# Two-layer transformer trunk: banded attention, sink attention, mLSTM, gated feed-forward

A Trainium2 kernel in Tile, and a series of changes to it. Each change is traced through the code, then its result is given.

Every dense product splits its operands into a high and a low F32R part and accumulates three matmuls per 128-row block into one PSUM bank, which ScalarE or VectorE then evacuates. Planned raw weights are loaded by DMA into `s4` slots of the `big` pool, split into `wh` and `wl` or, for `w_up`, into `wf` tiles, and consumed in the order of `plan_all`. The first `dense` call of each layer carries an `after` argument that finishes the second half of the layer input `h` and, in layer 0, the scales `self.r`, the bias tables and the release of `x`. Python generators passed to `mix` interleave projections, attention units and side work when the kernel is built; semaphores are generated, and a tile waits at its first write until a slot of its tag is free. PSUM is divided by tag: six `a` banks and two `d` banks.

## The inputs

The reference program's inputs, by name, type and shape:

~~~text
x: float32 [1, 1024, 1024]
p: float32 [2, 1, 1024, 256]
rel_bias: float32 [32, 10]
attn_norm: float32 [2, 1024]
w_in: float32 [2, 1024, 3224]
qk_conv: float32 [2, 5, 768]
gate_bias: float32 [2, 24]
sink_logits: float32 [2, 4]
mlstm_norm: float32 [2, 384]
w_out: float32 [2, 1024, 1024]
ffn_norm: float32 [2, 1024]
w_up: float32 [2, 1024, 5632]
w_down: float32 [2, 2816, 1024]
ple_proj: float32 [2, 256, 1024]
ple_gate: float32 [2, 1024, 1024]
final_norm: float32 [1024]
~~~

## The kernel

This version passes the check below. Parts that the changes do not touch are left out, as marked.

~~~python
import math
from contextlib import ExitStack
import numpy as np
import concourse.bass as bass
import concourse.tile as tile
from concourse import bacc as _bacc
from concourse import mybir
from concourse._compat import with_exitstack
from concourse.bass_utils import run_bass_kernel_spmd
from concourse.masks import make_identity
F32 = mybir.dt.float32
F32R = mybir.dt.float32r
AF = mybir.ActivationFunctionType
OP = mybir.AluOpType
AX = mybir.AxisListType
PSUM = bass.MemoryType.PSUM
DRAM = bass.MemoryType.DRAM
P = 128
S = 1024
D = 1024
DEPTH = 2
HD = 64
HA, HB, HC = 6, 4, 6
DFF = 2816
NFF = DFF // P
PLE = 256
NB = 32
EPS = 1e-6
NEG = -1e30
KT = D // P
NCH = S // P
GROUPS = ((64, 1, 1), (64, 4, 1), (128, 8, 2), (128, 1, 1))
FFN_CHUNKS = (8, 6, 6, 2)
NHEAD = 2
TAGS = {'psc': 'a', 'ppt': 'a', 'po': 'a', 'pk': 'a', 'pl': 'a', 'pss': 'a', 'psi': 'a', 'pso': 'a', 'pgc': 'a', 'pvt': 'a', 'pn': 'a', 'pyt': 'a', 'pv': 'a', 'pd': 'a', 'pe': 'a', 'a': 6}
NLATE = 2
NIN = 26
def ap_of(base, dims, offset):
    return bass.AP(base.tensor, base.offset + offset, dims)
def mix(*streams):
    live = [[0.0, i, g, rate] for i, (g, rate) in enumerate(streams)]
    now = 0.0
    while live:
        for s in sorted(live, key=lambda e: e[:2]):
            try:
                cost = next(s[2])
            except StopIteration:
                live.remove(s)
                break
            if cost is not None:
                now = max(now, s[0])
                s[0] += cost * s[3]
                break
            s[0] = max(s[0], now)
        else:
            raise RuntimeError("every stream waits for another")
def drain(g):
    for _ in g:
        pass
class Trunk:
    def __init__(self, ctx, tc, t):
        self.tc, self.nc, self.t = tc, tc.nc, t
        self.pinned = False
        self.tags = None
        ent = ctx.enter_context
        self.const = ent(tc.tile_pool(name="const", bufs=1))
        self.big = ent(tc.tile_pool(name="big", bufs=16))
        self.rhs = ent(tc.tile_pool(name="rhs", bufs=32))
        self.sm = ent(tc.tile_pool(name="sm", bufs=2))
        self.dram = ent(tc.tile_pool(name="dram", bufs=1, space=DRAM))
        self.att = None
        self.n = 0
        self.jobs = []
        self.njob = 0
        self.idma = 0
        self.isplit = 0
        self.wslot = self.slot
        self.beside = False
        self.weng = None
        self.spare = []
        self.ahead = 1
        self.raw = {}
        self.hl = {}
    def nm(self, s):
        self.n += 1
        return f"{s}{self.n}"
    def slot(self, s, dt=F32):
        return self.big.tile([P, S], dt, tag="s4", name=self.nm(s))
    def aslot(self, s, dt=F32):
        return self.att.tile([P, S], dt, tag="a4", name=self.nm(s), bufs=7)
    def half(self, s, dt=F32):
        return self.sm.tile([P, 512], dt, tag="s2", name=self.nm(s), bufs=10)
    def bank(self, s, tag="a"):
        if tag == "a" and self.tags:
            tag = self.tags.get(s, "s")
        return self.ps.tile([P, 512], F32, tag=tag, name=self.nm(s), bufs=(self.tags or {}).get(tag, 6 if tag == "a" else 2))
    def pairs(self, n, s, pool=None):
        pool = pool or self.rhs
        return [[tuple(pool.tile([P, 512], F32R, tag="hl", name=self.nm(s)) for _ in range(2)) for _ in range(2)]
                for _ in range(n)]
    def split(self, pair, src, cs=slice(0, 512), eng=None):
        nc = self.nc
        hi, lo = pair
        self.pin(nc.scalar.copy(hi[:, cs], src))
        self.pin((eng or nc.vector).tensor_tensor(lo[:, cs], src, hi.bitcast(F32)[:, cs], OP.subtract))
    def pin(self, ins):
        if self.pinned:
            self.tc.keep_in_program_order(ins)
    def plan(self, shape, *srcs):
        self.jobs.append((shape, srcs))
    def load(self, j):
        nc = self.nc
        while self.idma < len(self.jobs):
            shape, srcs = self.jobs[self.idma]
            if self.idma > j + (self.ahead if len(srcs) == 1 else 1):
                break
            n = math.prod(shape)
            ws = []
            for src in srcs:
                w = self.slot("wr")
                dst = w[:, :n]
                if len(shape) == 2:
                    dst = dst.rearrange("p (f c) -> p f c", f=shape[0])
                nc.sync.dma_start(dst, src)
                ws.append(w)
            self.raw[self.idma] = ws, n
            self.idma += 1
    def fetch(self, j, further=1):
        self.load(j)
        while self.isplit < len(self.jobs) and self.isplit <= j + further:
            if len(self.jobs[self.isplit][1]) > 1:
                break
            (w,), n = self.raw.pop(self.isplit)
            hl = self.wslot("wh", F32R), self.wslot("wl", F32R)
            self.split(hl, w[:, :n], slice(0, n), self.weng)
            self.hl[self.isplit] = hl
            self.isplit += 1
    def factors(self, j, skip=0):
        nc = self.nc
        self.load(j)
        (a, b), _ = self.raw.pop(j)
        self.isplit = j + 1
        ops = self.hl[j] = []
        lo, hi = slice(0, 512), slice(512, 1024)
        def put(src):
            w = self.slot("wf", F32R)
            ops.append((w[:, lo], w[:, hi]))
            self.split(ops[-1], src)
        for cs in (lo, hi)[skip:]:
            put(a[:, cs])
            yield
        s1, s2 = (self.fs.tile([P, 512], F32, tag="s", name=self.nm("s")) for _ in range(2))
        nc.gpsimd.tensor_tensor(s1, b[:, lo], b[:, hi], OP.add)
        nc.gpsimd.tensor_tensor(s2, s1, a[:, lo], OP.subtract)
        put(s2)
        yield
        put(s1)
        yield
        nc.gpsimd.tensor_tensor(s2, a[:, hi], s2, OP.subtract)
        put(s2)
        yield
        nc.gpsimd.tensor_tensor(s1, a[:, lo], b[:, lo], OP.subtract)
        put(s1)
        yield
        put(b[:, hi])
    def take(self, further=1):
        j = self.njob
        self.njob += 1
        self.fetch(j, further)
        return self.hl.pop(j)
    def product(self, hl, rhs, hf, ps, c0=0):
        nc = self.nc
        hi, lo = hl
        n = len(rhs)
        for k, r in enumerate(rhs):
            rh, rl = r[hf]
            ks = slice(c0 + k * P, c0 + k * P + P)
            nc.tensor.matmul(ps, hi[:, ks], rh, start=k == 0, stop=False)
            nc.tensor.matmul(ps, hi[:, ks], rl, start=False, stop=False)
            nc.tensor.matmul(ps, lo[:, ks], rh, start=False, stop=k == n - 1)
            if k < n - 1:
                yield 650.0
    def dense(self, rhs, halves, *evacs, after=(), tag="d"):
        hls = [self.take(int(e is evacs[-1] and len(evacs) == 1)) for e in evacs]
        steps, late = iter(after), []
        for hf in halves:
            for i, evac in enumerate(evacs):
                ps = self.bank("pd", "a" if after and (hf or i > 1) else tag)
                yield from self.product(hls[i], rhs, hf, ps)
                late.append((evac, hf, slice(hf * 512, hf * 512 + 512), ps))
                for step in next(steps, ()):
                    step()
                if not self.r or self.r[hf]:
                    for e, *args in late:
                        e(*args)
                    late.clear()
                yield 650.0
    def setup(self):
        nc, t, c = self.nc, self.t, self.const
        self.ident = c.tile([P, P], F32, name="ident")
        make_identity(nc, self.ident)
        one = self.half("one")[:, 0:P]
        nc.vector.memset(one, 1.0)
        self.ones = c.tile([P, P], F32R, name="ones")
        nc.vector.tensor_copy(self.ones, one)
        self.eps = c.tile([P, 1], F32, name="eps")
        nc.vector.memset(self.eps, EPS)
    def settings(self):
        nc, t, c = self.nc, self.t, self.const
        self.convw = c.tile([P, DEPTH, 6, 5], F32, name="convw")
        nc.sync.dma_start(self.convw, t["convw"])
        self.mnorm = c.tile([P, DEPTH, 3], F32, name="mnorm")
        nc.sync.dma_start(self.mnorm, t["mnorm"])
        nc.vector.tensor_scalar(self.mnorm, self.mnorm, 0.5, None, OP.mult)
        self.gbias = c.tile([64, DEPTH, 2], F32, name="gbias")
        nc.sync.dma_start(self.gbias, t["gbias"])
        self.sink = c.tile([P, DEPTH * HB], F32, name="sink")
        nc.sync.dma_start(self.sink, ap_of(t["sink"], [[0, P], [1, DEPTH * HB]], 0))
        self.nsink = c.tile([P, DEPTH * HB], F32, name="nsink")
        nc.vector.tensor_scalar(self.nsink, self.sink, -1.0, None, OP.mult)
    def tables(self):
        nc, t = self.nc, self.t
        n = 4 * (HA + HB)
        self.vecd = self.dram.tile([4, HA + HB, 512], F32, name="vecd")
        self.vrep = self.dram.tile([4, HA + HB, P, 512], F32, name="vrep")
        tb = self.att.tile([P, 3, 512], F32, tag="va", name=self.nm("tb"), bufs=2)
        rb, oh, mk = (tb[:, i] for i in range(3))
        tr = self.aslot("tr", F32R)
        ohr, rbr = tr[:, 0:512], tr[:, 512:]
        nc.sync.dma_start(oh, t["onehot"])
        nc.gpsimd.memset(rb[:, :n], 0.0)
        for g in range(4):
            nc.sync.dma_start(rb[g * NB : g * NB + NB, g * (HA + HB) : (g + 1) * (HA + HB)], t["rel_bias"])
        nc.sync.dma_start(mk[:n], t["bandmask"])
        nc.gpsimd.tensor_copy(ohr, oh)
        nc.vector.tensor_copy(rbr[:, :n], rb[:, :n])
        nc.vector.tensor_tensor(rbr[:, n : 2 * n], rb[:, :n], rbr[:, :n].bitcast(F32), OP.subtract)
        ps = self.bank("pv")
        for i in range(2):
            nc.tensor.matmul(ps[:n], rbr[:, i * n : i * n + n], ohr, start=i == 0, stop=i == 1)
        nc.vector.tensor_tensor(mk[:n], ps[:n], mk[:n], OP.add)
        nc.sync.dma_start(self.vecd.rearrange("g h c -> (g h) c"), mk[:n])
    def copies(self):
        nc = self.nc
        for g in range(4):
            h0, nh = (HA, HB) if g == 3 else (0, HA)
            nc.sync.dma_start(self.vrep[g, h0 : h0 + nh], ap_of(self.vecd, [[512, nh], [0, P], [1, 512]], (g * (HA + HB) + h0) * 512))
    def scratch(self):
        self.xd = self.dram.tile([KT, P, S], F32, name="xd")
        self.ud = self.dram.tile([3, S, HA * 66], F32, name="ud")
        self.yd = self.dram.tile([S, (HA + HC) * HD], F32, name="yd")
        self.sgd = self.dram.tile([3, P, S], F32, name="sgd")
        self.gd = self.dram.tile([NFF, P, S], F32, name="gd")
        self.md = self.dram.tile([64, S], F32, name="md")
        self.ad = self.dram.tile([64, NCH], F32, name="ad")
    def toeplitz(self, dst, g, h0, nh, width, shift, rows):
        src = ap_of(self.vrep, [[511, rows], [P * 512, nh], [1, width]], (g * (HA + HB) + h0) * P * 512 + shift)
        self.nc.sync.dma_start(dst, src)
    def squares(self, acc, xs, k):
        nc = self.nc
        a = acc[k % 2]
        if k < 2:
            nc.scalar.activation(a, xs, AF.Square)
        else:
            sq = self.half("sq")
            nc.scalar.activation(sq, xs, AF.Square)
            (nc.gpsimd if k in (2, 4) else nc.vector).tensor_tensor(a, a, sq, OP.add)
    def rsqrt(self, r, v, t, scale):
        nc = self.nc
        nc.scalar.activation(r, v, AF.Ln, scale=scale, bias=self.eps)
        nc.vector.tensor_scalar(t, v, -0.5 * scale, -0.5 * EPS, OP.mult, OP.add)
        nc.scalar.activation(r, r, AF.Exp, scale=-0.5)
        nc.vector.tensor_tensor(t, t, r, OP.mult)
        nc.vector.tensor_tensor(t, t, r, OP.mult)
        nc.vector.scalar_tensor_tensor(r, t, 1.5, r, OP.add, OP.mult)
    def logs(self):
        self.tc.keep_in_program_order(self.nc.scalar.preload_act_table_set("natural_log_exp_and_others"))
    def rstd(self, acc):
        nc = self.nc
        ps = self.bank("pn")
        for i, a in enumerate(acc):
            hl = self.half("ah", F32R), self.half("al", F32R)
            self.split(hl, a)
            nc.tensor.matmul(ps, self.ones, hl[0], start=i == 0, stop=False)
            nc.tensor.matmul(ps, self.ones, hl[1], start=False, stop=i == 1)
        r, t = self.half("rs"), self.half("rt")
        self.rsqrt(r, ps, t, 1.0 / D)
        return r
    def normalise(self, x, gi, acc, h, hf):
        return lambda: self.normed(x, gi, self.rstd(acc), h, hf)
    def normed(self, x, gi, r, h, hf):
        nc = self.nc
        cs = slice(hf * 512, hf * 512 + 512)
        for k in range(KT):
            y = self.half("ny")
            h[k][hf] = tuple(self.rhs.tile([P, 512], F32R, tag="hl", name=self.nm("h")) for _ in range(2))
# ... lines 297 to 301 left out
            else:
                nc.vector.tensor_tensor(lo, y, hi.bitcast(F32), OP.subtract)
    def ev_copy(self, dst, scale=None):
        nc = self.nc
        def f(hf, cs, ps):
            if self.r and self.beside:
                nc.scalar.copy(dst[:, cs], ps)
                nc.gpsimd.tensor_tensor(dst[:, cs], dst[:, cs], self.r[hf], OP.mult)
            elif self.r:
                nc.vector.scalar_tensor_tensor(dst[:, cs], ps, scale or 1.0, self.r[hf], OP.mult, OP.mult)
            elif scale is None:
                nc.scalar.copy(dst[:, cs], ps)
            else:
                nc.scalar.activation(dst[:, cs], ps, AF.Copy, scale=scale)
        return f
    def ev_parts(self, n, tls):
        def f(hf, cs, ps):
            s = 0.125 if n == "q" else 1.0
            if self.r:
                y = self.spare.pop() if self.spare else self.half("qk")
                self.nc.vector.scalar_tensor_tensor(y, ps, s, self.r[hf], OP.mult, OP.mult)
                ps, s = y, 1.0
            self.parts(n, tls, cs, ps, s)
        return f
# ... lines 326 to 339 left out
    def tokens(self, tl, g, T):
        if g == 0:
            return tl[:, T * P : T * P + P]
        if g == 1:
            return tl.rearrange("p (n r) -> p r n", r=4)[:, T // 2, (T % 2) * P : (T % 2) * P + P]
        return tl.rearrange("p (n r) -> p r n", r=8)[:, T, :]
    def values(self, vt, g, dst):
        nc = self.nc
        for i in range(2):
            ps = self.bank("pvt")
            for j in range(4):
                nc.tensor.transpose(ps[:, j * P : j * P + P], self.tokens(vt, g, 4 * i + j), self.ident)
            src = ps.rearrange("p (t h d) -> p t h d", t=4, h=2)
            if i:
                nc.scalar.copy(dst[:, 4:8, :, 0:64], src)
            else:
                nc.vector.tensor_copy(dst[:, 0:4, :, 0:64], src)
    def pipe(self, units, stages, lag):
        n = len(units)
        for i in range(n + lag[-1]):
            for s in range(len(stages) - 1, -1, -1):
                u = i - lag[s]
                if 0 <= u < n:
                    r = stages[s](units[u])
                    while r is None:
                        yield None
                        r = stages[s](units[u])
                    yield r
    def group_a(self, z):
# ... lines 369 to 371 left out
        def begin(p):
            va = self.att.tile([P, 3, NCH, 2, 65], F32, tag="va", name=self.nm("va"), bufs=2)
# ... lines 374 to 386 left out
        def bias(p, g, T, e):
            b0, b1 = st["b", p]
            if g == 0:
                return b0[:, 512 + e * P : 640 + e * P] if T == 7 else b0[:, e * 256 : e * 256 + 256]
            if g == 1:
                o = e * 384 + (0 if T % 2 else P)
                return b1[:, o : o + 256]
            return b0[:, 768 + e * P : 896 + e * P]
        def score(u):
# ... lines 396 to 403 left out
            us = self.sm.tile([P, 2, 66], F32, tag="us", name=self.nm("us"), bufs=6)
# ... lines 405 to 432 left out
        def flip(u):
            pr, wide, us = st[u]
            pt = self.bank("ppt")
            n = 2 * wide
            for b in range(n // P):
                nc.tensor.transpose(pt[:, b * P : b * P + P], pr[:, b * P : b * P + P], self.ident)
            pT = self.half("pT")
            nc.scalar.copy(pT[:, :wide], pt[:, :wide])
            nc.vector.tensor_copy(pT[:, wide:n], pt[:, wide:n])
            st[u] = (pT, wide, us)
            return 109.0 * (n // P)
# ... lines 444 to 476 left out
    def combine_a(self):
        nc = self.nc
        def join(T, w, u):
            nc.vector.reciprocal(w[:, 3], u[:, :, 64])
            y = self.half("ya")
            nc.vector.tensor_tensor(y[:, :384].rearrange("p (h d) -> p h d", d=HD), u[:, :, 0:64],
                                    w[:, 3].unsqueeze(2).broadcast_to([P, HA, HD]), OP.mult)
            nc.sync.dma_start(self.yd[T * P : T * P + P, 0:384], y[:, :384])
        last = None
        for T in range(NCH):
# ... lines 487 to 492 left out
            w = self.sm.tile([P, 4, HA], F32, tag="w3", name=self.nm("w3"))
# ... lines 494 to 508 left out
    def group_b(self, li, z, yT):
# ... lines 510 to 512 left out
        def begin():
            n = NCH * 2 * 65
            tile = self.att.tile([P, 3 * n], F32, tag="va", name=self.nm("va"), bufs=2)
# ... lines 516 to 520 left out
            more = self.att.tile([P, 3, S], F32R, tag="va", name=self.nm("qk"), bufs=2)
# ... lines 522 to 532 left out
        def span(T):
            t0 = max(T - 1, 0)
            return t0, min(T + 2, NCH) - t0
        def score(u):
# ... lines 537 to 541 left out
            if h == 0:
                st["m", T] = self.sm.tile([P, HB], F32, tag="mb", name=self.nm("mb"), bufs=4)
# ... lines 544 to 610 left out
        yield from self.pipe(units, (score, flip, weigh, turn), (0, 2, 4, 7))
    def turn(self, li, yT):
        nc = self.nc
        for i in range(2):
# ... lines 615 to 648 left out
    def gates(self, li, ig, fg):
        nc = self.nc
        R = 64
# ... lines 652 to 669 left out
            def v(x):
                return x[rr] if st == 1 else x[rr, ::-1]
# ... lines 672 to 674 left out
        ex = self.sm.tile([64, 3, NCH], F32, tag="gex", name=self.nm("gex"), bufs=1)
# ... lines 676 to 697 left out
        self.cols = self.sm.tile([P, NCH, 4, 2, HC], F32, tag="cols", name=self.nm("cols"), bufs=1)
# ... lines 699 to 707 left out
        self.alt = self.sm.tile([P, 2, 3, NCH], F32, tag="alt", name=self.nm("alt"), bufs=1)
# ... lines 709 to 711 left out
    def group_c(self, li, va, q, k):
        nc = self.nc
        cols = self.cols
        self.rc = self.sm.tile([P, NCH, HC], F32, tag="rc", name=self.nm("rc"), bufs=1)
        st = self.att.tile([P, NCH, 3, 2, 65], F32, tag="va", name=self.nm("cst"), bufs=2)
        nc.gpsimd.memset(st[:, 0, :, 0], 0.0)
        nc.gpsimd.memset(st[:, NCH - 1, :, 1], 0.0)
        def local(c, d):
            pk = self.bank("pk")
            for f in range(3):
                nc.tensor.transpose(pk[:, f * P : f * P + P], k[f][:, c * P : c * P + P], self.ident)
            ke = self.half("ke")
            nc.vector.tensor_tensor(ke[:, :384].rearrange("p (h d) -> p h d", d=HD), pk[:, :384].rearrange("p (h d) -> p h d", d=HD),
                                    cols[:, c, 1, d].unsqueeze(2).broadcast_to([P, HC, HD]), OP.mult)
            return ke
# ... lines 727 to 787 left out
        def weigh(c):
# ... lines 789 to 794 left out
            den = self.sm.tile([P, HC, 2], F32, tag="den", name=self.nm("den"))
# ... lines 796 to 809 left out
        yield from self.pipe(list(range(NCH)), (decay, score, weigh), (0, 1, 2))
        self.logs()
        rc, rt = (a[:, : NCH * HC].rearrange("p (c h) -> p c h", c=NCH) for a in (self.half("rc"), self.half("rt")))
        self.rsqrt(rc, self.rc, rt, 1.0 / HD)
        self.rc = rc
    def plan_all(self):
        t = self.t
        for li in range(DEPTH):
            for f in range(NIN):
                self.plan((S,), t["w_in"][li, f])
            for f in range(KT):
                self.plan((768,), t["w_out"][li, f, :, 0:768])
            for i in range(2):
                self.plan((4, 256), t["w_out"][li, 4 * i : 4 * i + 4, :, 768:1024].rearrange("f p c -> p f c"))
            for f in range(NFF):
                self.plan((S,), t["w_up"][li, f], t["w_up"][li, NFF + f])
            f0 = 0
            for n in FFN_CHUNKS:
                c0, c1 = f0 * P, (f0 + n) * P
                if n > 2:
                    for o in range(KT):
                        self.plan((n * P,), t["w_down"][li, o, :, c0:c1])
                else:
                    for i in range(2):
                        self.plan((4, 256), t["w_down"][li, 4 * i : 4 * i + 4, :, c0:c1].rearrange("f p c -> p f c"))
                f0 += n
            for _ in range(2):
                for f in range(KT):
                    self.plan((S,), t["ple_gate"][li, f])
    def mixers(self, li, h, after, yT, x):
        nc = self.nc
        hs = (0, 1)
        z = {}
        def plain(*names, new=self.slot, after=()):
            evs, tls = [], {}
            for n in names:
                if n[0] in ("q", "k") and len(n) == 2 and n != "kb":
                    tls[n] = [new("z", F32R) for _ in range(3 if n[0] == "q" else 2)]
                    evs.append(self.ev_parts(n[0], tls[n]))
                else:
                    tls[n] = new("z")
                    evs.append(self.ev_copy(tls[n], 0.125 if n[0] == "q" else None))
            yield from self.dense(h, hs, *evs, after=after)
            z.update(tls)
        if self.r:
            spare = self.att.tile([P, 4, 512], F32, tag="va", name=self.nm("qk"), bufs=2)
            self.spare = [spare[:, i] for i in range(4)]
        drain(plain(("v", 0), ("q", 0), ("k", 0), new=self.aslot, after=after))
        def project():
            ig, fg = self.slot("ig"), self.slot("fg")
            def evg(hf, cs, ps):
                for dst, p0 in ((ig, 0), (fg, 64)):
                    if self.r:
                        nc.vector.tensor_tensor(dst[0:64, cs], ps[p0 : p0 + 64], self.r[hf][p0 : p0 + 64], OP.mult)
                    else:
                        nc.scalar.copy(dst[0:64, cs], ps[p0 : p0 + 64])
            yield from self.dense(h, hs, evg)
            z["gates"] = (ig, fg)
            del ig, fg
            for p in (1, 2):
                for n in "vqk":
                    yield from plain((n, p), new=self.aslot if p == 2 and n != "v" else self.slot)
            while ("q", 2) in z and ("v", 2) in z:
                yield None
            vc = self.att.tile([P, 3, NCH, 2, 65], F32, tag="va", name=self.nm("vc"), bufs=2)
            nc.gpsimd.memset(vc[:, :, :, :, 64:65], 1.0)
            for j in range(3):
                yield from plain("vt")
                yield 650.0
                self.values(z.pop("vt"), 0, vc[:, j])
# ... lines 880 to 882 left out
            for j in range(6):
                self.beside = True
                yield from plain("zc")
                self.beside = False
                out.append(self.conv(li, j, z.pop("zc")))
            z["kc"], z["qc"] = out[:3], out[3:]
            for j in range(3):
                tl = self.slot("sg")
                def evo(hf, cs, ps):
                    if self.r:
                        nc.vector.tensor_tensor(tl[:, cs], ps, self.r[hf], OP.mult)
                        ps = tl[:, cs]
                    nc.scalar.activation(tl[:, cs], ps, AF.Tanh, scale=0.5)
                    nc.vector.tensor_scalar(tl[:, cs], tl[:, cs], 1.0, None, OP.add)
                    nc.sync.dma_start(self.sgd[j][:, cs], tl[:, cs])
# ... lines 898 to 902 left out
        def side():
            while "gates" not in z:
                yield None
            yield from self.gates(li, *z.pop("gates"))
            z["cols"] = True
            while "ua" not in z:
                yield None
            yield from self.combine_a()
        def attend():
            yield from self.group_a(z)
            z["ua"] = True
            while "qc" not in z or "cols" not in z:
                yield None
            yield from self.group_c(li, z["vc"], z["qc"], z["kc"])
            z["done"] = True
        mix((attend(), 0.85), (project(), 1.0), (side(), 1.0))
        for _ in range(KT):
            yT.append([tuple(self.rhs.tile([P, 512], F32R, tag="hl", name=self.nm("y")) for _ in range(2)) for _ in range(2)])
# ... lines 921 to 924 left out
        def stream(f):
            xt = self.slot("x")
            nc.sync.dma_start(xt, src[f])
            x.append(xt)
        def add(f, hf, ps):
            cs = slice(hf * 512, hf * 512 + 512)
            nc.vector.tensor_tensor(x[f][:, cs], x[f][:, cs], ps, OP.add)
        def rest(f, hf, acc):
            cs = slice(hf * 512, hf * 512 + 512)
            ps = self.bank("pd")
            yield from self.product(hl[f // 4], yT[6:], hf, ps, (f % 4) * 256)
            add(f, hf, ps)
            nc.sync.dma_start(self.xd[f][:, cs], x[f][:, cs])
            self.squares(acc, x[f][:, cs], f)
            yield 650.0
        def first():
            for f in range(KT - NLATE):
                stream(f)
                yield from self.dense(yT[:6], hs, lambda hf, cs, ps: add(f, hf, ps))
            late = []
            self.wslot = self.aslot
            for f in range(KT - NLATE, KT):
                stream(f)
                late.append(self.take(int(f < KT - 1)))
            self.wslot = self.slot
            hl.extend((self.take(), self.take(0)))
            def lates(hf):
                for i, w in enumerate(late):
                    ps = self.bank("pd", "d")
                    yield from self.product(w, yT[:6], hf, ps)
                    add(KT - NLATE + i, hf, ps)
                    yield 650.0
                    for _ in range(2):
                        if norm:
                            next(norm[0], None)
            yield from lates(0)
            while "y0" not in z:
                yield None
            self.logs()
            for f in range(KT):
                yield from rest(f, 0, acc)
            norm.append(self.right(x, 2 * li + 1, lambda: self.rstd(acc), rt))
            yield from lates(1)
        mix((self.group_b(li, z, yT), 1.0), (first(), 1.0))
        return acc, rt, norm[0], rest
    def layer(self, li, h, after):
        nc, t, tc = self.nc, self.t, self.tc
        yT, x = [], []
        with tc.tile_pool(name=f"att{li}", bufs=1) as self.att, tc.tile_pool(name=f"psa{li}", bufs=1, space=PSUM) as self.ps:
            self.tags = TAGS
            acc, rt, norm, rest = self.mixers(li, h, after, yT, x)
        self.tags = None
        with tc.tile_pool(name=f"psf{li}", bufs=1, space=PSUM) as self.ps:
            fill = self.factors(self.njob)
            next(fill), next(fill)
            acc = self.half("acc"), self.half("acc")
            for f in range(KT):
                drain(rest(f, 1, acc))
                next(norm, None)
            drain(norm)
            del yT, rest
            with tc.tile_pool(name=f"fs{li}", bufs=2) as self.fs, tc.tile_pool(name=f"ffn{li}", bufs=24) as gp:
                return self.feed(li, x, acc, rt, gp, fill)
    def right(self, x, gi, r, rt, gp=None):
        nc = self.nc
        r = r()
        hf = int(gp is not None)
        cs = slice(hf * 512, hf * 512 + 512)
        h0, h1 = slice(0, 512), slice(512, 1024)
        K2 = KT // 2
        def put(name, src, k, pool=self.rhs, eng=nc.vector):
            hi, lo = (pool.tile([P, 512], F32R, tag="hl", name=self.nm("r")) for _ in range(2))
            nc.scalar.copy(hi, src)
            eng.tensor_tensor(lo, src, hi.bitcast(F32), OP.subtract)
            rt.setdefault(name, []).append((hi, lo))
        def norm(k):
            xs = x[k][:, cs]
            nc.vector.scalar_tensor_tensor(xs, xs, self.g[:, gi, k : k + 1], r, OP.mult, OP.mult)
        if hf == 0:
            for k in range(KT):
                norm(k)
                put("b11" if k < K2 else "b21", x[k][:, h0], k, eng=nc.gpsimd)
                yield
            return
        for k in range(K2):
            u, v = x[k], x[k + K2]
            norm(k)
            nc.vector.tensor_tensor(u[:, h0], u[:, h1], u[:, h0], OP.subtract)
            norm(k + K2)
            t2 = self.half("t2")
            nc.vector.tensor_tensor(t2, v[:, h1], u[:, h0], OP.subtract)
            put("t2", t2, k, gp)
            nc.gpsimd.tensor_tensor(v[:, h0], t2, v[:, h0], OP.subtract)
        for k in range(K2):
            put("t1", x[k][:, h0], k)
        for k in range(K2):
            put("b22", x[k + K2][:, h1], k, eng=nc.gpsimd)
        for k in range(K2):
            u, v = x[k], x[k + K2]
            nc.vector.tensor_tensor(u[:, h1], v[:, h1], u[:, h1], OP.subtract)
            put("t3", u[:, h1], k, gp)
        for k in range(K2):
            put("t4", x[k + K2][:, h0], k, gp, eng=nc.vector if k % 2 else nc.gpsimd)
        yield
    def part(self, w, right):
        nc = self.nc
        hi, lo = w
        ps = self.bank("pd")
        for k, (rh, rl) in enumerate(right):
            ks = slice(k * P, k * P + P)
            nc.tensor.matmul(ps, hi[:, ks], rh, start=k == 0, stop=False)
            nc.tensor.matmul(ps, hi[:, ks], rl, start=False, stop=False)
            nc.tensor.matmul(ps, lo[:, ks], rh, start=False, stop=k == KT // 2 - 1)
        return ps
    def silu(self, g):
        self.tc.keep_in_program_order(self.nc.scalar.activation(g, g, AF.Silu))
    def head(self, ps):
        nc = self.nc
        g, u = self.half("g"), self.half("g")
        nc.scalar.copy(u, ps[0])
        nc.vector.tensor_tensor(g, u, ps[1], OP.add)
        return g, u
    def up(self, rt, f, ops, gu):
        nc = self.nc
        add = lambda out, a, b, op=OP.add: nc.vector.tensor_tensor(out, a, b, op)
# ... lines 1050 to 1068 left out
    def feed(self, li, x, acc, rt, gp, fill):
# ... lines 1070 to 1076 left out
        for f in range(1, 1 + NHEAD):
            ops = []
            for cs in (slice(0, 512), slice(512, 1024)):
                a, hi, lo = (gp.tile([P, 512], dt, tag="hl", name=self.nm("wf")) for dt in (F32, F32R, F32R))
# ... lines 1081 to 1101 left out
        def gather(f, pool, gs):
            g = self.pairs(1, "g", pool)[0]
            for hf in hs:
                gr = self.half("gr")
                nc.sync.dma_start(gr, self.gd[f][:, hf * 512 : hf * 512 + 512])
                self.split(g[hf], gr)
            gs.append(g)
        f0, gs = 0, []
        for i, n in enumerate(FFN_CHUNKS):
# ... lines 1111 to 1116 left out
            if n > 2:
# ... lines 1118 to 1122 left out
                    def ev(hf, cs, ps):
                        nc.vector.tensor_tensor(x[o][:, cs], x[o][:, cs], ps, OP.add)
# ... lines 1125 to 1128 left out
                gs = nxt
        del nxt
        pp = self.pairs(PLE // P, "p", gp)
        for k in range(PLE // P):
            for hf in hs:
                pr = self.half("pr")
                nc.sync.dma_start(pr, t["p"][li, k, :, hf * 512 : hf * 512 + 512])
                self.split(pp[k][hf], pr)
        pw = self.pairs(2, "pw", gp)
        for i in range(4):
            pr = self.half("pr")
            nc.sync.dma_start(pr.rearrange("p (f c) -> p f c", f=2), t["ple_proj"][li, 2 * i : 2 * i + 2].rearrange("f p c -> p f c"))
            self.split(pw[i // 2][i % 2], pr)
        xp = [[None, None] for _ in range(KT)]
        hl = [self.take(), self.take()]
        for hf in hs:
            cs = slice(hf * 512, hf * 512 + 512)
            for o in range(KT):
                ps = self.bank("pd")
                drain(self.product(hl[o // 4], gs, hf, ps, (o % 4) * 256))
                nc.vector.tensor_tensor(x[o][:, cs], x[o][:, cs], ps, OP.add)
                xp[o][hf] = tuple(self.rhs.tile([P, 512], F32R, tag="hl", name=self.nm("xp")) for _ in range(2))
                self.split(xp[o][hf], x[o][:, cs])
        del gs, hl
        hn = [[None, None] for _ in range(KT)]
        for hf in hs:
            acc = self.half("acc"), self.half("acc")
            cs = slice(hf * 512, hf * 512 + 512)
            for f in range(KT):
                pe = self.bank("pe")
                drain(self.product(pw[f // 4][(f // 2) % 2], pp, hf, pe, (f % 2) * 256))
                def ev(hf, cs, ps):
                    tg = self.half("tg")
                    nc.scalar.activation(tg, ps, AF.Tanh, scale=0.5)
                    if f == KT - 1:
                        self.logs()
                    nc.vector.scalar_tensor_tensor(tg, tg, 1.0, pe, OP.add, OP.mult)
                    nc.vector.scalar_tensor_tensor(x[f][:, cs], tg, 0.5, x[f][:, cs], OP.mult, OP.add)
                    self.squares(acc, x[f][:, cs], f)
                    if li < DEPTH - 1:
                        if hf:
                            nc.sync.dma_start(self.xd[f], x[f])
                drain(self.dense(xp, (hf,), ev))
            if li < DEPTH - 1:
                after = self.normalise(x, 2 * li + 2, acc, hn, hf)
                if hf == 0:
                    after()
                else:
                    after = [[after]]
            else:
                r = self.rstd(acc)
                for k in range(1, KT, 3):
                    nc.scalar.activation(x[k][:, cs], x[k][:, cs], AF.Copy, scale=self.g[:, 4, k : k + 1])
                for k in range(KT):
                    if k % 3 == 1:
                        nc.gpsimd.tensor_tensor(x[k][:, cs], x[k][:, cs], r, OP.mult)
                    else:
                        nc.vector.scalar_tensor_tensor(x[k][:, cs], x[k][:, cs], self.g[:, 4, k : k + 1], r, OP.mult, OP.mult)
                    nc.sync.dma_start(self.out[k, :, cs], x[k][:, cs])
        return hn, after
    def trunk(self, out):
        nc, t = self.nc, self.t
        self.out = out
        self.scratch()
        self.g = self.const.tile([P, 5, KT], F32, name="gains")
        nc.sync.dma_start(self.g, t["norms"])
        x = [self.slot("x") for _ in range(KT)]
        self.plan_all()
        self.load(-1)
        for hf in range(2):
            cs = slice(hf * 512, hf * 512 + 512)
            for k in range(KT):
                nc.sync.dma_start(x[k][:, cs], t["x"][k, :, cs])
            if hf == 0:
                self.setup()
                self.load(1)
        h = [[None, None] for _ in range(KT)]
        self.r = [None, None]
        def split(hf):
            cs = slice(hf * 512, hf * 512 + 512)
            last = None
            for k in range(KT):
                y = self.half("ny")
                self.pin(nc.vector.tensor_scalar(y, x[k][:, cs], self.g[:, 0, k : k + 1], None, OP.mult))
                if hf == k == 0:
                    self.fetch(-1)
                h[k][hf] = tuple(self.rhs.tile([P, 512], F32R, tag="hl", name=self.nm("h")) for _ in range(2))
                if last:
                    self.split(*last)
                last = h[k][hf], y, slice(0, 512), nc.gpsimd if k % 2 else nc.vector
            self.split(*last)
        def scale(hf):
            acc = self.half("acc"), self.half("acc")
            for k in range(KT):
                self.squares(acc, x[k][:, hf * 512 : hf * 512 + 512], k)
            self.r[hf] = self.rstd(acc)
        self.pinned = True
        split(0)
        def free():
            x.clear()
            self.ahead = 2
        def unpin():
            self.pinned = False
        self.r = [None, None]
        after = [[unpin, lambda: split(1)], [], [self.logs], [lambda: scale(0)], [self.settings, self.tables, lambda: scale(1), free], [self.copies]]
        for li in range(DEPTH):
            h, after = self.layer(li, h, after)
            self.r = None
@with_exitstack
def trunk_kernel(ctx, tc, t, out):
    Trunk(ctx, tc, t).trunk(out)
def bucket_table():
    half_b = NB // 2
    exact = half_b // 2
    onehot = np.zeros((4, NB, 512), np.float32)
    mask = np.full((4, 512), NEG, np.float32)
    for g, (half, dil, step) in enumerate(GROUPS):
        for rel in range(-255, 256):
            if abs(rel) > half or rel % step:
                continue
            n = abs(rel * dil)
# ... lines 1250 to 1254 left out
def lay_weight(w):
    l, kk, ff = w.shape
    return np.ascontiguousarray(
        w.reshape(l, kk // P, P, ff // P, P).transpose(0, 3, 2, 1, 4).reshape(l, ff // P, P, kk))
def layout(x, p, rel_bias, attn_norm, w_in, qk_conv, gate_bias, sink_logits, mlstm_norm, w_out, ffn_norm, w_up, w_down,
           ple_proj, ple_gate, final_norm):
    a = lambda v: np.asarray(v, np.float32)
    x, p, w_in, gate_bias = a(x), a(p), a(w_in), a(gate_bias)
    qa, ka, va, qb, kb, vb, qc, kc, vc, oc, gc = np.split(w_in, np.cumsum([384, 384, 384, 256, 128, 128, 384, 384, 384, 384]), axis=2)
    qb = np.concatenate([qb[:, :, h * 64 : h * 64 + 64] for h in (0, 2, 1, 3)], axis=2)
    gw = np.zeros((DEPTH, D, P), np.float32)
    gb = np.zeros((64, DEPTH, 2), np.float32)
    for i, r in enumerate((0, 64, 32, 96)):
        gw[:, :, r : r + HC] = gc[:, :, i * HC : i * HC + HC]
        gb[r % 64 : r % 64 + HC, :, r // 64] = gate_bias[:, i * HC : i * HC + HC].T
    heads = [w[:, :, i * P : i * P + P] for i in range(3) for w in (va, qa, ka)]
    col = lambda v: a(v).reshape(-1, KT, P).transpose(2, 0, 1)
    an, fn = col(attn_norm), col(ffn_norm)
    onehot, mask = bucket_table()
# ... lines 1274 to 1294 left out
def kernel(**inputs):
    arrays = layout(**inputs)
    nc = _bacc.Bacc("TRN2", target_bir_lowering=False, num_devices=1)
    t = {k: nc.dram_tensor(k, v.shape, mybir.dt.from_np(v.dtype), kind="ExternalInput").ap() for k, v in arrays.items()}
    out = nc.dram_tensor("out_0_dram", (KT, P, S), F32, kind="ExternalOutput").ap()
    with tile.TileContext(nc) as tc:
        trunk_kernel(tc, t, out)
    r = run_bass_kernel_spmd(nc, [arrays], core_ids=[0])
    y = np.asarray(r.results[0]["out_0_dram"])
    return np.ascontiguousarray(y.reshape(D, S).T).reshape(1, S, D)
~~~

## The check

Each version is built for the chip and then run in the instruction-level simulator with its race detector on. The run must end, and the outputs must be finite and agree with the reference within bounds. A version can fail by a data race (a PSUM bank conflict among them), a semaphore race, a deadlock, NaN or inf, wrong values, a read of memory that it has not written, or a refusal by the build. The simulator fills memory that was never written with NaN and refuses most reads of bytes that still belong to an earlier tile. Tile gives a tile its slot at its first write; tiles of one tag take their slots in the order in which the code first writes them, while other ready work may be reordered; a deadlock over slots is found when the kernel is built.

## Change 1, to the kernel above

~~~diff
--- before.py
+++ after.py
@@ -32,7 +32,7 @@
 GROUPS = ((64, 1, 1), (64, 4, 1), (128, 8, 2), (128, 1, 1))
 FFN_CHUNKS = (8, 6, 6, 2)
 NHEAD = 2
-TAGS = {'psc': 'a', 'ppt': 'a', 'po': 'a', 'pk': 'a', 'pl': 'a', 'pss': 'a', 'psi': 'a', 'pso': 'a', 'pgc': 'a', 'pvt': 'a', 'pn': 'a', 'pyt': 'a', 'pv': 'a', 'pd': 'a', 'pe': 'a', 'a': 6}
+TAGS = {'pd': 'a', 'pn': 'a', 'psc': 'c', 'ppt': 'a', 'po': 'o', 'pk': 'a', 'pl': 'a', 'pss': 'c', 'psi': 'o', 'pso': 'o', 'pgc': 's', 'a': 2, 'c': 2, 'o': 1, 's': 1}
 NLATE = 2
 NIN = 26
 def ap_of(base, dims, offset):
@@ -185,7 +185,7 @@
         steps, late = iter(after), []
         for hf in halves:
             for i, evac in enumerate(evacs):
-                ps = self.bank("pd", "a" if after and (hf or i > 1) else tag)
+                ps = self.bank("pd", "a" if self.r and after and (hf or i > 1) else tag)
                 yield from self.product(hls[i], rhs, hf, ps)
                 late.append((evac, hf, slice(hf * 512, hf * 512 + 512), ps))
                 for step in next(steps, ()):
~~~

This change divides the attention-phase PSUM banks into tags `a` (2), `c` (2), `o` (1) and `s` (1) beside `d`, and sends `pd` to `a` in `dense` only while `self.r` is set. Two things are to be checked: whether `scale(0)` and `scale(1)` can get a `pn` bank while `late` holds `pd` banks, and whether group B and C tiles sharing the single `o` bank are released in order.

In layer 0 `self.r = [None, None]` is a non-empty list and so counts as true, which leaves the first `dense` on its old choice of tags. Products 0 and 1 of half 0 take the two `d` banks. The third product of half 0 and the first of half 1 take `a`, and with `'a': 2` that tag is full. `late` is emptied here only when `self.r[hf]` is set, so nothing has been evacuated when the fourth step, `scale(0)`, is traced.

Its `rstd` calls `self.bank("pn")`, a third tile on two `a` banks. The half 0 bank returns after the `k` evacuation, which multiplies by `self.r[0]`; `rsqrt` makes that value from this very `pn`. The half 1 bank waits for `self.r[1]`, which `scale(1)` makes later from another `pn` on `a`. The `pn` waits for a bank and both banks wait for a `pn`.

The `o` bank is a tag of its own and serves attention work, which `mixers` starts after `drain(plain(...))`. It holds no `a` bank and cannot open this circle.

Verdict: it deadlocks.

Result: the version deadlocked.

~~~text
DeadlockException: Deadlock detected!
Tile gex2536_13010 (needed by I-13011, InstMemset from kernel.py::677) is waiting for a slot of tag 'gex' of pool 'sm' (bufs=1); all of that tag's slots are held by gex221_1020.
Tile pn87_365 (needed by I-370, InstMatmult from kernel.py::284) is waiting for a slot of tag 'a' of pool 'psa0' (bufs=2); all of that tag's slots are held by pd77_292, pd78_318.
Tile pd135_610 (needed by I-611, InstMatmult from kernel.py::178) is waiting for a slot of tag 'd' of pool 'psa0' (bufs=2); all of that tag's slots are held by pd51_194, pd76_267.
[cut]
~~~

## Change 2, to the kernel above

~~~diff
--- before.py
+++ after.py
@@ -32,7 +32,6 @@
 GROUPS = ((64, 1, 1), (64, 4, 1), (128, 8, 2), (128, 1, 1))
 FFN_CHUNKS = (8, 6, 6, 2)
 NHEAD = 2
-TAGS = {'psc': 'a', 'ppt': 'a', 'po': 'a', 'pk': 'a', 'pl': 'a', 'pss': 'a', 'psi': 'a', 'pso': 'a', 'pgc': 'a', 'pvt': 'a', 'pn': 'a', 'pyt': 'a', 'pv': 'a', 'pd': 'a', 'pe': 'a', 'a': 6}
 NLATE = 2
 NIN = 26
 def ap_of(base, dims, offset):
@@ -61,12 +60,12 @@
     def __init__(self, ctx, tc, t):
         self.tc, self.nc, self.t = tc, tc.nc, t
         self.pinned = False
-        self.tags = None
         ent = ctx.enter_context
         self.const = ent(tc.tile_pool(name="const", bufs=1))
         self.big = ent(tc.tile_pool(name="big", bufs=16))
         self.rhs = ent(tc.tile_pool(name="rhs", bufs=32))
         self.sm = ent(tc.tile_pool(name="sm", bufs=2))
+        self.ps = ent(tc.tile_pool(name="ps", bufs=1, space=PSUM))
         self.dram = ent(tc.tile_pool(name="dram", bufs=1, space=DRAM))
         self.att = None
         self.n = 0
@@ -91,9 +90,7 @@
     def half(self, s, dt=F32):
         return self.sm.tile([P, 512], dt, tag="s2", name=self.nm(s), bufs=10)
     def bank(self, s, tag="a"):
-        if tag == "a" and self.tags:
-            tag = self.tags.get(s, "s")
-        return self.ps.tile([P, 512], F32, tag=tag, name=self.nm(s), bufs=(self.tags or {}).get(tag, 6 if tag == "a" else 2))
+        return self.ps.tile([P, 512], F32, tag=tag, name=self.nm(s), bufs=6 if tag == "a" else 2)
     def pairs(self, n, s, pool=None):
         pool = pool or self.rhs
         return [[tuple(pool.tile([P, 512], F32R, tag="hl", name=self.nm(s)) for _ in range(2)) for _ in range(2)]
@@ -180,20 +177,16 @@
             nc.tensor.matmul(ps, lo[:, ks], rh, start=False, stop=k == n - 1)
             if k < n - 1:
                 yield 650.0
-    def dense(self, rhs, halves, *evacs, after=(), tag="d"):
+    def dense(self, rhs, halves, *evacs, after=None, tag="d"):
         hls = [self.take(int(e is evacs[-1] and len(evacs) == 1)) for e in evacs]
-        steps, late = iter(after), []
         for hf in halves:
             for i, evac in enumerate(evacs):
-                ps = self.bank("pd", "a" if after and (hf or i > 1) else tag)
+                ps = self.bank("pd", "a" if len(evacs) == 3 and (i == 2 or hf) else tag)
                 yield from self.product(hls[i], rhs, hf, ps)
-                late.append((evac, hf, slice(hf * 512, hf * 512 + 512), ps))
-                for step in next(steps, ()):
-                    step()
-                if not self.r or self.r[hf]:
-                    for e, *args in late:
-                        e(*args)
-                    late.clear()
+                if after is not None:
+                    after()
+                    after = None
+                evac(hf, slice(hf * 512, hf * 512 + 512), ps)
                 yield 650.0
     def setup(self):
         nc, t, c = self.nc, self.t, self.const
@@ -840,7 +833,7 @@
         nc = self.nc
         hs = (0, 1)
         z = {}
-        def plain(*names, new=self.slot, after=()):
+        def plain(*names, new=self.slot, after=None):
             evs, tls = [], {}
             for n in names:
                 if n[0] in ("q", "k") and len(n) == 2 and n != "kb":
@@ -970,21 +963,18 @@
     def layer(self, li, h, after):
         nc, t, tc = self.nc, self.t, self.tc
         yT, x = [], []
-        with tc.tile_pool(name=f"att{li}", bufs=1) as self.att, tc.tile_pool(name=f"psa{li}", bufs=1, space=PSUM) as self.ps:
-            self.tags = TAGS
+        with tc.tile_pool(name=f"att{li}", bufs=1) as self.att:
             acc, rt, norm, rest = self.mixers(li, h, after, yT, x)
-        self.tags = None
-        with tc.tile_pool(name=f"psf{li}", bufs=1, space=PSUM) as self.ps:
-            fill = self.factors(self.njob)
-            next(fill), next(fill)
-            acc = self.half("acc"), self.half("acc")
-            for f in range(KT):
-                drain(rest(f, 1, acc))
-                next(norm, None)
-            drain(norm)
-            del yT, rest
-            with tc.tile_pool(name=f"fs{li}", bufs=2) as self.fs, tc.tile_pool(name=f"ffn{li}", bufs=24) as gp:
-                return self.feed(li, x, acc, rt, gp, fill)
+        fill = self.factors(self.njob)
+        next(fill), next(fill)
+        acc = self.half("acc"), self.half("acc")
+        for f in range(KT):
+            drain(rest(f, 1, acc))
+            next(norm, None)
+        drain(norm)
+        del yT, rest
+        with tc.tile_pool(name=f"fs{li}", bufs=2) as self.fs, tc.tile_pool(name=f"ffn{li}", bufs=24) as gp:
+            return self.feed(li, x, acc, rt, gp, fill)
     def right(self, x, gi, r, rt, gp=None):
         nc = self.nc
         r = r()
@@ -1173,8 +1163,6 @@
                 after = self.normalise(x, 2 * li + 2, acc, hn, hf)
                 if hf == 0:
                     after()
-                else:
-                    after = [[after]]
             else:
                 r = self.rstd(acc)
                 for k in range(1, KT, 3):
@@ -1194,14 +1182,14 @@
         nc.sync.dma_start(self.g, t["norms"])
         x = [self.slot("x") for _ in range(KT)]
         self.plan_all()
-        self.load(-1)
+        self.load(-2)
         for hf in range(2):
             cs = slice(hf * 512, hf * 512 + 512)
             for k in range(KT):
                 nc.sync.dma_start(x[k][:, cs], t["x"][k, :, cs])
             if hf == 0:
                 self.setup()
-                self.load(1)
+                self.load(0)
         h = [[None, None] for _ in range(KT)]
         self.r = [None, None]
         def split(hf):
@@ -1224,13 +1212,17 @@
             self.r[hf] = self.rstd(acc)
         self.pinned = True
         split(0)
-        def free():
+        def after():
+            split(1)
+            self.pinned = False
+            self.logs()
+            scale(0)
+            self.settings()
+            self.tables()
+            scale(1)
             x.clear()
             self.ahead = 2
-        def unpin():
-            self.pinned = False
-        self.r = [None, None]
-        after = [[unpin, lambda: split(1)], [], [self.logs], [lambda: scale(0)], [self.settings, self.tables, lambda: scale(1), free], [self.copies]]
+            self.copies()
         for li in range(DEPTH):
             h, after = self.layer(li, h, after)
             self.r = None
~~~

This change uses one PSUM pool throughout, makes `after` a single callable run after the first product, and delays the first weight loads. Two things are to be checked: whether `x`, the raw weights and the first three split pairs fit the 16 `s4` slots until `x` is freed, and whether everything `after()` runs can finish while the first `pd` bank awaits its evacuation.

With `ahead` at 1, `load(-2)` loads nothing, `load(0)` loads jobs 0 and 1, and `fetch(-1)` splits job 0. The three `take(0)` calls load jobs 2 and 3 and split jobs 1 and 2. When the last `wl` is written, the `wr` tiles of jobs 0 and 1 have been read and returned. Live are eight `x`, two `wr` and six `wh` or `wl`, which is 16 of 16. No split waits for `x`, so the pinned `split(1)` behind them is free to run.

The first `pd` holds one `d` bank. `after()` asks `a` for `pn`, `pv` and `pn`, three of six, while no `pd` is on `a`. `split(1)` brings `hl` to 32 of 32. `tb` and `spare` fill the two `va` slots, and `tr` plus six `z` tiles make seven `a4`. Nothing in `after()` reads that `pd` or a `z` tile, so `self.r[0]` and `self.r[1]` get made. Each evacuation then directly follows its product. Six and two banks fill the eight of PSUM.

Verdict: it passes the check.

Result: the version passed the check.

## Change 3, on top of change 2

~~~diff
--- before.py
+++ after.py
@@ -77,7 +77,7 @@
         self.beside = False
         self.weng = None
         self.spare = []
-        self.ahead = 1
+        self.ahead = 2
         self.raw = {}
         self.hl = {}
     def nm(self, s):
@@ -181,7 +181,7 @@
         hls = [self.take(int(e is evacs[-1] and len(evacs) == 1)) for e in evacs]
         for hf in halves:
             for i, evac in enumerate(evacs):
-                ps = self.bank("pd", "a" if len(evacs) == 3 and (i == 2 or hf) else tag)
+                ps = self.bank("pd", tag)
                 yield from self.product(hls[i], rhs, hf, ps)
                 if after is not None:
                     after()
@@ -216,10 +216,7 @@
         n = 4 * (HA + HB)
         self.vecd = self.dram.tile([4, HA + HB, 512], F32, name="vecd")
         self.vrep = self.dram.tile([4, HA + HB, P, 512], F32, name="vrep")
-        tb = self.att.tile([P, 3, 512], F32, tag="va", name=self.nm("tb"), bufs=2)
-        rb, oh, mk = (tb[:, i] for i in range(3))
-        tr = self.aslot("tr", F32R)
-        ohr, rbr = tr[:, 0:512], tr[:, 512:]
+        rb, oh, mk, rbr, ohr = (self.rhs.tile([P, 512], dt, tag="hl", name=self.nm("tb")) for dt in (F32, F32, F32, F32R, F32R))
         nc.sync.dma_start(oh, t["onehot"])
         nc.gpsimd.memset(rb[:, :n], 0.0)
         for g in range(4):
@@ -1213,15 +1210,14 @@
         self.pinned = True
         split(0)
         def after():
-            split(1)
             self.pinned = False
+            self.settings()
             self.logs()
             scale(0)
-            self.settings()
             self.tables()
+            split(1)
             scale(1)
             x.clear()
-            self.ahead = 2
             self.copies()
         for li in range(DEPTH):
             h, after = self.layer(li, h, after)
~~~

This change sets `ahead` to 2 from the start, keeps every `pd` of `dense` on its given tag, moves the `tables` tiles into `rhs`, and runs `split(1)` unpinned after `tables`. Two things are to be checked: whether the `s4` slots the first three `take` calls need can be freed by the reordered `after()`, and whether the 32 `hl` slots serve `h` and the five `tables` tiles.

With `ahead` at 2, jobs 0 to 2 are loaded before the first `dense` and jobs 3 and 4 inside its `take` calls. At the split of job 2, eight `x`, three `wr` and four `wh` or `wl` are live. `wh` is the 16th tile and `wl` the 17th, so `wl` must wait for `x`. The remaining readers of `x` are `scale(0)`, `split(1)` and `scale(1)`. `self.pinned = False` now stands in front of all three, so none is held behind the waiting subtract on VectorE. `self.logs()` stays in order on ScalarE behind the copy into `wh`, which has its slot. The three finish, `x` returns eight slots, and `wl` is written.

On `hl`, half 0 of `h` takes 16 and the five `tables` tiles make 21. Eleven tiles of half 1 fit at once; the other five wait for tiles whose readers, the copies, the subtract, the add, the `pv` matmuls and the store to `vecd`, use nothing from half 1. `pn` and `pv` have the six `a` banks. Each `pd` on `d` is evacuated before the next product is traced, so two banks alternate.

Verdict: it passes the check.

Result: the version passed the check.

## Change 4, to the kernel above

~~~diff
--- before.py
+++ after.py
@@ -185,7 +185,7 @@
         steps, late = iter(after), []
         for hf in halves:
             for i, evac in enumerate(evacs):
-                ps = self.bank("pd", "a" if after and (hf or i > 1) else tag)
+                ps = self.bank("pd", "a" if self.r and after and (hf or i > 1) else tag)
                 yield from self.product(hls[i], rhs, hf, ps)
                 late.append((evac, hf, slice(hf * 512, hf * 512 + 512), ps))
                 for step in next(steps, ()):
~~~

This change makes `dense` move `pd` to tag `a` only when `self.r` is set as well as `after`, so the second layer's first call stays on `d`. Two things are to be checked: whether the two `d` banks are evacuated in time for that layer's six products, and whether the first layer, with `self.r` a list of `None`, still gets enough banks for its `late` tiles.

For layer 1 `self.r` is `None`, so all six `pd` tiles now take tag `d`, which has two banks. `not self.r` holds, so `late` is emptied after every product. Only the first evacuation has a step in front of it: `after = [[after]]` runs `normalise` for half 1. That takes one `pn` from `a`, where no `pd` sits, and writes `h[k][1]`; it reads no `pd`. The evacuation follows, and each later product is evacuated before the next is traced. For its bank, product n + 2 therefore waits only for the evacuation of product n. The destinations are one `v`, three `q` and two `k` tiles, six of the seven `a4` slots.

In layer 0 `self.r = [None, None]` has length two and is true whatever its elements are, so the tags stay as they were. Two `late` tiles lie on `d` and three on `a`. `pn` after the fourth product, then `pv` and `pn` after the fifth, bring `a` to six of six with none returned. `scale(1)` then sets `self.r[1]`, and all five are evacuated.

Verdict: it passes the check.

Result: the version passed the check.

## Change 5, on top of change 2

~~~diff
--- before.py
+++ after.py
@@ -77,7 +77,7 @@
         self.beside = False
         self.weng = None
         self.spare = []
-        self.ahead = 1
+        self.ahead = 2
         self.raw = {}
         self.hl = {}
     def nm(self, s):
~~~

This change raises the initial `self.ahead` from 1 to 2, so raw weights are loaded one job further ahead from the start. Two things are to be checked: whether `x`, the raw `wr` tiles and the `wh` and `wl` tiles of the first three `take` calls fit the 16 `s4` slots, and whether the pinned `split` instructions let `x` be released without waiting on one another.

With `ahead` at 2, `load(-2)` loads job 0 and `load(0)` loads jobs 1 and 2. The `take` of job 1 loads job 3 and the `take` of job 2 loads job 4, each before its own split. The `wr` tiles of jobs 0 and 1 return after their splits. When job 2 is split, eight `x`, the `wr` tiles of jobs 2, 3 and 4 and four `wh` or `wl` are live, 15 in all. `wh` takes the 16th slot and `wl` needs a 17th.

The `wr` of job 2 is read by the very subtract that writes this `wl`. Jobs 3 and 4 are split later, into `s4` tiles that come behind it. The `wh` and `wl` tiles held are needed by half 1 products, which read the `h[k][1]` that `split(1)` writes. `x` is also read by `split(1)`, which `after()` runs before `self.pinned = False`. Its `nc.vector.tensor_scalar` is pinned on VectorE behind the subtract. `wl` waits for a slot, and all 16 holders wait for `wl`.

Verdict: it deadlocks.

Result: the version deadlocked.

~~~text
DeadlockException: Deadlock detected!
Tile gex2536_13002 (needed by I-13003, InstMemset from kernel.py::670) is waiting for a slot of tag 'gex' of pool 'sm' (bufs=1); all of that tag's slots are held by gex221_1020.
Tile wl51_193 (needed by I-195, InstTensorTensor from kernel.py::102) is waiting for a slot of tag 's4' of pool 'big' (bufs=16); all of that tag's slots are held by wh14_124, wh47_186, wh50_192, wl15_125, wl48_187, wr12_112, wr46_184, wr49_190, x1_81, x2_82, x3_83, x4_84, x5_85, x6_86, x7_87, x8_88.
If the tiles on a line above must be live at the same time, raise bufs= for their tag or give some of them another tag.
  line 1292, in kernel: with tile.TileContext(nc) as tc:
~~~

## Change 6, on top of change 3

~~~diff
--- before.py
+++ after.py
@@ -77,7 +77,7 @@
         self.beside = False
         self.weng = None
         self.spare = []
-        self.ahead = 2
+        self.ahead = 1
         self.raw = {}
         self.hl = {}
     def nm(self, s):
@@ -181,7 +181,7 @@
         hls = [self.take(int(e is evacs[-1] and len(evacs) == 1)) for e in evacs]
         for hf in halves:
             for i, evac in enumerate(evacs):
-                ps = self.bank("pd", tag)
+                ps = self.bank("pd", "a" if len(evacs) == 3 and (i == 2 or hf) else tag)
                 yield from self.product(hls[i], rhs, hf, ps)
                 if after is not None:
                     after()
@@ -1210,12 +1210,12 @@
         self.pinned = True
         split(0)
         def after():
+            split(1)
             self.pinned = False
-            self.settings()
             self.logs()
             scale(0)
+            self.settings()
             self.tables()
-            split(1)
             scale(1)
             x.clear()
             self.copies()
~~~

This change returns `ahead` to 1 and four `pd` tiles of the three-output `dense` to tag `a`, and runs `split(1)` pinned ahead of `scale(0)` and `tables`, whose tiles stay in `rhs`. Two things are to be checked: whether the five `tables` tiles can get `hl` slots once both halves of `h` are written, and whether the `pv` and `pn` banks are obtainable before the later `pd` tiles on `a`.

`split(0)` writes eight pairs into tag `hl`, 16 tiles, and `after()` now begins with `split(1)`, which writes 16 more: 32 of 32. In `tables` the first write to a `tb` tile is `nc.sync.dma_start(oh, t["onehot"])`, the 33rd `hl` tile. It needs an `h` tile to return, and an `h` tile returns only when all its products have read it.

On tag `a` the code first writes the `pn` of `scale(0)`, then `pv` in `tables`, then the `pn` of `scale(1)`. After them come four `pd` tiles chosen by `len(evacs) == 3 and (i == 2 or hf)`. Six banks are enough in number, but tiles of one tag are first written in code order. `pv` is written by matmuls that read `ohr`, which is copied from `oh`.

So `pv` waits for `oh`, and the four `pd` tiles wait behind `pv`. The third product of half 0 reads every `h[k][0]`, and those of half 1 read every `h[k][1]`. None of the 32 slots returns, and `oh` waits for one.

Verdict: it deadlocks.

Result: the version deadlocked.

~~~text
DeadlockException: Deadlock detected!
Tile gex2538_13003 (needed by I-13004, InstMemset from kernel.py::667) is waiting for a slot of tag 'gex' of pool 'sm' (bufs=1); all of that tag's slots are held by gex223_1021.
Tile tb92_325 (needed by I-329, InstDMACopy from kernel.py::220) is waiting for a slot of tag 'hl' of pool 'rhs' (bufs=32); all of that tag's slots are held by h15_126, h16_127, h18_130, h19_131, h21_136, h22_137, h24_142, h25_143, h27_148, h28_149, h30_154, h31_155, h33_160, h34_161, h36_166, h37_167, h53_221, h54_222, h56_225, h57_226, h59_231, h60_232, h62_237, h63_238, h65_243, h66_244, h68_249, h69_250, h71_255, h72_256, h74_261, h75_262.
Tile va340_1536 (needed by I-1537, InstMemset from kernel.py::364) is waiting for a slot of tag 'va' of pool 'att0' (bufs=2); all of that tag's slots are held by qk38_175, va117_542.
[cut]
~~~
